# Transformer block with pooling, retention and product-key experts in split precision

A Trainium2 kernel in Tile, and a series of changes to it. Each change is traced through the code, then its result is given.

Weights arrive as a stream of chunks: `fill` issues DMAs from the sync queue into `raw` (or a pool given with the chunk), and `loaded` keeps them in order. An `ada` chunk is reduced on VectorE into one column of `self.mod`. A weight chunk is cut into two halves, and each is split by ScalarE and VectorE (or GpSimd) into a high and a low float32r part, so that `mm3` forms a product with three matmuls into one PSUM bank. `tick` runs queued side work, such as evacuation, squares and norms, between groups of eight contraction steps. Slots are passed on when a tile's last accessor is done, and the semaphores come from the recorded reads and writes of each tile.

## The inputs

The reference program's inputs, by name, type and shape:

~~~text
x: float32 [1, 512, 2048]
c: float32 [1, 2048]
positions: int32 [1, 512]
norm_mix_gain: float32 [1, 2048]
w_ada: float32 [1, 2048, 12288]
b_ada: float32 [1, 12288]
w_in: float32 [1, 2048, 18432]
pool_w: float32 [1, 4, 512, 512]
pool_scale: float32 [1, 2048]
ret_norm_gain: float32 [1, 4096]
w_branch_pool: float32 [1, 2048, 2048]
w_branch_ret: float32 [1, 4096, 2048]
w_out: float32 [1, 2048, 2048]
norm_ffn_gain: float32 [1, 2048]
peer_w_query: float32 [1, 2048, 2048]
peer_sub_keys: float32 [1, 8, 2, 128, 128]
peer_u: float32 [1, 16384, 2048]
peer_v: float32 [1, 16384, 2048]
final_norm_gain: float32 [2048]
~~~

## The kernel

This version passes the check below. Parts that the changes do not touch are left out, as marked.

~~~python
from contextlib import ExitStack
import numpy as np
import concourse.bass as bass
import concourse.tile as tile
from concourse import mybir
from concourse.masks import make_identity
FT = mybir.dt.float32
FR = mybir.dt.float32r
I32 = mybir.dt.int32
U32 = mybir.dt.uint32
AF = mybir.ActivationFunctionType
OP = mybir.AluOpType
AX = mybir.AxisListType
P = 128
T = 512
D = 2048
KT = D // P
TT = T // P
HEADS = 8
EPS = 1e-6
GC = 16
G = 8
NG = 128
ND = T - NG
GROUPS = (1, 3, 2, 0)
UP_ADA = (3, 3, 2, 2, 2, 2, 2, 0)
MIXES = (5, 11, 17, 23)
ADA_TURNS = {1: (0,), 2: (1,), 3: (2, 3), 4: (4,), 5: (5,), 6: (6, 7), 7: (8,), 8: (9,), 9: (10, 11), 10: (12,),
             11: (13,), 12: (14,), 13: (15,)}
MAGIC = 12582912.0
TWO_PI = 6.283185307179586476925
def _pieces(value, grids):
    out = []
    for g in grids:
        q = np.floor(value * 2.0 ** g) / 2.0 ** g
        out.append(float(q))
        value -= q
    out.append(float(np.float32(value)))
    return out
class Mixer:
    def __init__(self, ctx, tc, a):
        self.ctx, self.tc, self.nc, self.a = ctx, tc, tc.nc, a
        self.pools()
    def pool(self, name, bufs=1, **kw):
        return self.ctx.enter_context(self.tc.tile_pool(name=name, bufs=bufs, **kw))
    def pools(self):
        self.ps = self.pool("ps", 8, space=bass.MemoryType.PSUM)
        self.dram = self.pool("dr", 1, space=bass.MemoryType.DRAM)
        self.const = self.pool("const", 1)
        self.raw = self.pool("raw", 3)
        self.wh = self.pool("wh", 3)
        self.wl = self.pool("wl", 3)
        self.ring_scope = ExitStack()
        self.ring = self.ring_scope.enter_context(self.tc.tile_pool(name="ring", bufs=36))
    def bank(self, cols=T):
        b = self.ps.tile([P, T], FT, name="bank")
        return b[:, :cols] if cols != T else b
    def split(self, src, h, l, eng=None):
        nc = self.nc
        nc.scalar.copy(out=h, in_=src)
        (eng or nc.vector).tensor_tensor(out=l, in0=src, in1=h.bitcast(FT), op=OP.subtract)
    def ring_pair(self, src, cols=T):
        h = self.ring.tile([P, T], FR, name="act")
        l = self.ring.tile([P, T], FR, name="act")
        h, l = h[:, :cols], l[:, :cols]
        self.split(src, h, l)
        return h, l
    def mm3(self, out, w, x, start, stop):
        mm = self.nc.tensor.matmul
        mm(out, w[0], x[0], start=start, stop=False)
        mm(out, w[0], x[1], start=False, stop=False)
        mm(out, w[1], x[0], start=False, stop=stop)
    def stream(self, chunks):
        self.todo = list(chunks)
        self.loaded = []
        self.ready = []
        self.fill()
    ahead = 3
    low_engine = None
    low_turns = False
    converted = 1
    def fill(self):
        while self.todo and len(self.loaded) < self.ahead:
            src, consume, *pool = self.todo.pop(0)
            t = (pool[0] if pool else self.raw).tile([P, D], FT, name="rawc")
            dst = t if len(src.shape) == 2 else t.rearrange("p (e d) -> p e d", e=src.shape[1])
            self.nc.sync.dma_start(out=dst, in_=src)
            self.loaded.append([t, consume, 0])
    def consume(self):
        t, consume, _ = self.loaded.pop(0)
        consume(t)
        self.fill()
    def convert(self, eng=None, pair=None):
        while self.loaded and self.loaded[0][1] is not None:
            self.consume()
        if not self.loaded:
            return
        c = self.loaded[0]
        t, _, s = c
        h, l = (pair or self.next_pair)()
        if self.low_turns:
            self.low_engine = None if self.low_engine else self.nc.gpsimd
        self.split(t[:, s * 1024:(s + 1) * 1024], h, l, eng or self.low_engine)
        self.ready.append((h, l))
        c[2] += 1
        if c[2] == 2:
            self.loaded.pop(0)
            self.fill()
    extra_pair = None
    pairs_made = 0
    cycle = 4
    def pair_of(self, pool, other=None):
        return pool.tile([P, D // 2], FR, name="whc"), (other or pool).tile([P, D // 2], FR, name="wlc")
    def next_pair(self):
        self.pairs_made += 1
        if self.extra_pair and self.pairs_made % self.cycle >= 3:
            return self.extra_pair()
        return self.pair_of(self.wh, self.wl)
    def half(self):
        if not self.ready:
            self.convert()
        r = self.ready.pop(0)
        while self.loaded and len(self.ready) < self.converted:
            self.convert()
        return r
    def gemm_t(self, x, chunks=1, n=T):
        out = self.bank(n)
        total = 16 * chunks
        for k in range(total):
            if k % 8 == 0:
                h, l = self.half()
            s = slice((k % 8) * P, (k % 8 + 1) * P)
            self.mm3(out, (h[:, s], l[:, s]), x[k], k == 0, k == total - 1)
            if k % 8 == 7:
                self.tick()
        return out
    due = ()
    def after(self, n, fn):
        self.due = list(self.due) + [[n, fn]]
    def tick(self):
        run = []
        for d in self.due:
            d[0] -= 1
            if d[0] <= 0:
                run.append(d)
        self.due = [d for d in self.due if d[0] > 0]
        for d in run:
            d[1]()
    def flush(self):
        while self.due:
            self.tick()
    def ada(self, j):
        nc = self.nc
        def consume(t):
            nc.vector.scalar_tensor_tensor(
                out=t, in0=t, scalar=1.0, in1=self.cond, op0=OP.mult, op1=OP.mult,
                accum_out=self.mod[:, j:j + 1])
        return (self.a["w_ada"][j], consume)
    def mod_done(self, part):
        s = slice(part * KT, (part + 1) * KT)
        m = self.nc.vector.tensor_tensor
        m(out=self.mod[:, s], in0=self.mod[:, s], in1=self.bada[:, s], op=OP.add)
    def square(self, total, x, first, tmp, eng=None):
        nc = self.nc
        if first:
            nc.scalar.activation(out=total, in_=x, func=AF.Square)
            return
        q = tmp.tile([P, T], FT, name="sq")
        nc.scalar.activation(out=q, in_=x, func=AF.Square)
        (eng or nc.vector).tensor_tensor(out=total, in0=total, in1=q, op=OP.add)
    def warm_sqrt(self, after):
        t = self.const.tile([P, 1], FT, name="warm")
        self.nc.scalar.activation(out=t, in_=after, func=AF.Sqrt)
    def inv_rms(self, totals, pool, lo=0, hi=T):
        return self.spread(self.diagonals(self.token_rms(totals, pool, lo, hi), pool), lo)
    def token_rms(self, totals, pool, lo=0, hi=T):
        nc, n = self.nc, (hi - lo) // P
        ss = self.bank()
        for t in range(n):
            for i, x in enumerate(totals):
                nc.tensor.matmul(ss[:, t:t + 1], x[:, t * P:(t + 1) * P], self.ones[:, 0:1],
                                 start=i == 0, stop=i == len(totals) - 1)
        return self.newton(ss[:, :n], pool, 1.0 / D, [P, n], f"rm{lo}")
    def diagonals(self, r, pool):
        out = []
        for t in range(r.shape[1]):
            d = pool.tile([P, P], FT, name="diag", bufs=4)
            self.nc.vector.tensor_scalar(out=d, in0=self.ident, scalar1=r[:, t:t + 1], scalar2=None, op0=OP.mult)
            out.append(d)
        return out
    def spread(self, diagonals, lo=0):
        rb = self.bank()
        for t, d in enumerate(diagonals):
            self.nc.tensor.matmul(rb[:, lo + t * P:lo + (t + 1) * P], self.ones, d, start=True, stop=True)
        return rb
    def newton(self, ss, pool, scale, shape, name):
        nc = self.nc
        v = pool.tile(shape, FT, name=name + "v", bufs=1)
        r = pool.tile(shape, FT, name=name + "r", bufs=1)
        t = pool.tile(shape, FT, name=name + "t", bufs=1)
# ... lines 201 to 208 left out
    def constants(self):
        nc, a, c = self.nc, self.a, self.const
        self.ones = c.tile([P, P], FT, name="ones")
        nc.vector.memset(self.ones, 1.0)
        self.ident = c.tile([P, P], FT, name="ident")
        make_identity(nc, self.ident)
        self.iota = c.tile([P, P], FT, name="iota")
        nc.gpsimd.dma_start(out=self.iota, in_=a["iota"].to_broadcast([P, P]))
        self.mod = c.tile([P, 96], FT, name="mod")
        self.bada = c.tile([P, 96], FT, name="bada")
        self.gains = c.tile([P, 3, KT], FT, name="gains")
        self.rgain = c.tile([P, 32], FT, name="rgain")
        self.sc = c.tile([P, 2, KT], FT, name="sc")
        nc.scalar.dma_start(out=self.bada, in_=a["b_ada"])
        for i, n in enumerate(("norm_mix_gain", "pool_scale", "norm_ffn_gain")):
            (nc.gpsimd if i else nc.scalar).dma_start(out=self.gains[:, i, :], in_=a[n])
        nc.gpsimd.dma_start(out=self.rgain, in_=a["ret_norm_gain"])
    def condition(self, pool):
        self.cond = pool.tile([P, D], FT, name="cond")
        self.nc.sync.dma_start(out=self.cond, in_=self.a["c"].to_broadcast([P, D]))
        self.nc.scalar.activation(out=self.cond, in_=self.cond, func=AF.Silu)
    def scale_of(self, part, gain, slot, k=None):
        nc = self.nc
        s = slice(0, KT) if k is None else slice(k, k + 1)
        m = slice(part * KT + s.start, part * KT + s.stop)
        out = self.sc[:, slot, s]
        nc.vector.scalar_tensor_tensor(out=out, in0=self.mod[:, m], scalar=1.0, in1=self.gains[:, gain, s],
                                       op0=OP.add, op1=OP.mult)
    def start(self):
        nc, a = self.nc, self.a
        stt, tt = nc.vector.scalar_tensor_tensor, nc.vector.tensor_tensor
        self.u = self.dram.tile([KT, P, T], FT, name="u")
        self.rd = self.dram.tile([P, T], FT, name="rd")
        with ExitStack() as cs:
            tp = lambda n, b=1: cs.enter_context(self.tc.tile_pool(name=n, bufs=b))
            p1, cp, tmp, ap = tp("st1"), tp("cp"), tp("st2", 2), tp("st3", 3)
            with self.tc.manual_schedule():
                x = [p1.tile([P, 4, T], FT, name=f"x{i}") for i in range(4)]
                xk = [x[k // 4][:, k % 4, :] for k in range(KT)]
                def load(i):
                    nc.sync.dma_start(out=x[i], in_=a["x"][:, 4 * i:4 * i + 4, :])
                self.cond = cp.tile([P, D], FT, name="cond")
                nc.sync.dma_start(out=self.cond, in_=a["c"].to_broadcast([P, D]))
                nc.scalar.activation(out=self.cond, in_=self.cond, func=AF.Silu)
                load(0)
                one = cp.tile([P, KT], FT, name="one")
                nc.vector.tensor_scalar(out=one, in0=self.bada[:, KT:2 * KT], scalar1=1.0, scalar2=None, op0=OP.add)
                seq = []
                for k in range(KT):
                    seq.append((*self.ada(KT + k), ap))
                    if k % 2 == 0:
                        seq.append((a["w_up0"][k // 2], None))
                self.ahead = 5
                self.stream(seq + self.main_chunks(ap))
                load(1)
                banks = [self.bank() for _ in range(8)]
                self.hn, raws, scaled = [], [], []
                def weights():
                    t, consume, _ = self.loaded.pop(0)
                    assert consume is None
                    raws.extend([(t, 0), (t, 1)])
                    self.fill()
                def convert():
                    t, i = raws.pop(0)
                    pair = self.next_pair()
                    self.split(t[:, i * 1024:(i + 1) * 1024], *pair)
                    return pair
                def scale_in():
                    k = len(scaled)
                    self.consume()
                    o = self.sc[:, 0, k:k + 1]
                    stt(out=o, in0=self.mod[:, KT + k:KT + k + 1], scalar=one[:, k:k + 1],
                        in1=self.gains[:, 0, k:k + 1], op0=OP.add, op1=OP.mult)
                    scaled.append(o)
                def scale(k):
                    h = self.ring.tile([P, T], FR, name="act")
                    l = self.ring.tile([P, T], FR, name="act")
                    nc.scalar.mul(out=h, in_=xk[k], mul=scaled[k])
                    stt(out=l, in0=xk[k], scalar=scaled[k], in1=h.bitcast(FT), op0=OP.mult, op1=OP.subtract)
                    self.hn.append((h, l))
                scale_in()
                weights()
                pair = convert()
                scale(0)
                scale_in()
                for k in range(KT):
                    wh, wl = pair
                    if k + 1 < KT:
# ... lines 297 to 300 left out
                        if k + 2 < KT:
                            scale_in()
                    else:
                        self.convert()
                    for n in range(8):
                        s = slice(n * P, (n + 1) * P)
                        self.mm3(banks[n], (wh[:, s], wl[:, s]), self.hn[k], k == 0, k == KT - 1)
                    if k in (1, 4):
                        load(2 + k // 4)
                def evacuate(i, bank):
                    u = tmp.tile([P, T], FT, name="u")
                    nc.scalar.copy(out=u, in_=bank)
                    nc.gpsimd.dma_start(out=self.u[i], in_=u)
                total = cp.tile([P, T], FT, name="total")
                r = cp.tile([P, T], FT, name="r")
                found = []
                def spread():
                    nc.scalar.copy(out=r, in_=self.spread(found[1]))
                    nc.gpsimd.dma_start(out=self.rd, in_=r)
                def over_rms(k):
                    tt(out=xk[k], in0=xk[k], in1=r, op=OP.mult)
                evacuate(0, banks[0])
                evacuate(1, banks[1])
                for i in range(2, 8):
                    self.after(i // 2, lambda i=i: evacuate(i, banks[i]))
                for k in range(KT):
                    self.after(1 + k // 3, lambda k=k: self.square(total, xk[k], k == 0, tmp))
                self.after(6, lambda: self.warm_sqrt(self.ones[:, 0:1]))
                self.after(7, lambda: found.append(self.token_rms([total], cp)))
                self.after(8, lambda: found.append(self.diagonals(found[0], cp)))
                self.after(9, spread)
                for k in range(KT):
                    self.after(10 + k // 3, lambda k=k: over_rms(k))
                for n in range(8):
                    b = self.gemm_t(self.hn)
                    self.after(1, lambda b=b, n=n: evacuate(8 + n, b))
                assert len(self.ready) == 1 and len(self.loaded) > 1
                m = self.mod[:, :KT]
                tt(out=m, in0=m, in1=self.bada[:, :KT], op=OP.add)
                def shift(k):
                    if k % 4 == 0:
                        shift.z = ap.tile([P, 4, T], FT, name="rawc")
                    z = shift.z[:, k % 4, :]
                    h, l = self.hn[k]
                    nc.scalar.activation(out=z, in_=xk[k], func=AF.Identity, bias=self.mod[:, k:k + 1],
                                         scale=self.sc[:, 0, k:k + 1])
                    nc.vector.tensor_copy(out=h, in_=z)
                    tt(out=l, in0=z, in1=h.bitcast(FT), op=OP.subtract)
                a0 = self.ready.pop(0)
                t0 = self.loaded.pop(0)[0]
                t1 = self.loaded.pop(0)[0]
                raws[:] = [(t1, 0), (t0, 1), (t1, 1)]
                shift(0)
                shift(1)
                self.tick()
                b0 = convert()
                shift(2)
                shift(3)
                a1 = convert()
                for k in range(4, KT):
                    shift(k)
                self.fill()
                out = [self.bank(), self.bank()]
                def step(i, hf, kk, w):
                    k = hf * 8 + kk
                    s = slice(kk * P, (kk + 1) * P)
                    self.mm3(out[i], (w[0][:, s], w[1][:, s]), self.hn[k], k == 0, k == KT - 1)
                for kk in range(8):
                    step(0, 0, kk, a0)
                    step(1, 0, kk, b0)
                b1 = convert()
                for kk in range(4):
                    step(0, 1, kk, a1)
                for kk in range(4):
                    step(0, 1, 4 + kk, a1)
# ... lines 376 to 382 left out
    def rotary_tables(self, tmp):
        nc, a = self.nc, self.a
        ts, stt = nc.vector.tensor_scalar, nc.vector.scalar_tensor_tensor
        self.cos = self.trig.tile([P, T], FT, name="cos")
        self.sin = self.trig.tile([P, T], FT, name="sin")
        invf = self.const.tile([P, 1], FT, name="invf")
        nc.gpsimd.dma_start(out=invf, in_=a["inv_freq"])
        pos = tmp.tile([P, T], I32, name="rp2")
        nc.gpsimd.dma_start(out=pos, in_=a["positions"].to_broadcast([P, T]))
        yield
        c = _pieces(TWO_PI, (4, 11, 18))
        kk = _pieces(float(65536 - 10430 * np.longdouble("6.283185307179586476925286766559")), (4, 11, 18))
        r, h, n = self.sin, self.cos, tmp.tile([P, T], FT, name="rp1")
# ... lines 396 to 404 left out
        yield
        stt(out=n, in0=h, scalar=sum(kk), in1=r, op0=OP.mult, op1=OP.add)
        yield
        ts(out=n, in0=n, scalar1=1.0 / TWO_PI, scalar2=MAGIC, op0=OP.mult, op1=OP.add)
# ... lines 409 to 431 left out
    def main_chunks(self, pool):
        a = self.a
        first = []
        for i, n in enumerate(UP_ADA):
            first.append((a["w_up1"][i], None))
            first += [(*self.ada(k), pool) for k in range(sum(UP_ADA[:i]), sum(UP_ADA[:i + 1]))]
        seq = []
        for h in range(HEADS):
            seq += [a["w_q"][2 * h], a["w_q"][2 * h + 1], a["w_k"][2 * h], a["w_k"][2 * h + 1]]
            seq += [a["w_v"][4 * h + c] for c in range(4)]
            seq += [a["w_g"][4 * h + c] for c in range(4)]
        for i in range(2 * KT):
            seq.append(a["w_ap"][i] if i < KT else a["w_ar"][i - KT])
            if i in MIXES:
                seq.append(a["pool_w"][GROUPS[MIXES.index(i)]])
        seq = first + [(s, None) for s in seq]
        tail = []
        for part, w in ((2, a["w_bp"]), (3, a["w_br"][:KT]), (4, a["w_br"][KT:]), (5, a["w_o"])):
            for i in range(KT):
                tail.append((w[i], None))
                tail += [self.ada(part * KT + k) for k in ADA_TURNS.get(i, ())]
        for i in range(KT):
            tail.append((a["w_qy"][i], None))
        tail += [(a["ut"][e], None) for e in range(P)]
        for g in range(P // G):
            for q in range(4):
                for e in (g * G, g * G + 4):
                    src = a["v"][e * P:(e + 4) * P, q * T:(q + 1) * T]
                    tail.append((src.rearrange("(e p) d -> p e d", p=P), None))
        return seq + tail
    def pool_branch(self, cs):
        nc, a = self.nc, self.a
        self.mixed = self.dram.tile([KT, P, T], FT, name="mixed")
        PAD = 16
        tp = lambda n, b: cs.enter_context(self.tc.tile_pool(name=n, bufs=b))
        up, pk, ob, cp = tp("pu", 4), tp("pk", 8), tp("po", 2), tp("pc", 1)
        cnt = cp.tile([P, 4, PAD], FT, name="cnt")
        nc.gpsimd.dma_start(out=cnt, in_=a["inv_count"].to_broadcast([P, 4, PAD]))
        r = cp.tile([P, T], FT, name="r")
        nc.gpsimd.dma_start(out=r, in_=self.rd)
        pooled = [[] for _ in GROUPS]
        tt = nc.vector.tensor_tensor
        def window(turn, i):
            g = GROUPS[turn]
            raw = ob.tile([P, T], FT, name="raw")
            nc.gpsimd.dma_start(out=raw, in_=self.u[4 * turn + i])
            u = up.tile([P, PAD + T], FT, name="u")
            nc.vector.memset(u[:, :PAD], 0.0)
            tt(out=u[:, PAD:], in0=raw, in1=r, op=OP.mult)
            s = u
            for lvl in range(g + 1):
                w = 1 << lvl
                s2 = up.tile([P, PAD + T], FT, name="u")
# ... lines 485 to 488 left out
            q = ob.tile([P, T], FT, name="pq")
# ... lines 490 to 494 left out
            h = pk.tile([P, T], FR, name="ph")
            l = pk.tile([P, T], FR, name="pl")
            self.split(q, h, l)
            pooled[turn].append((h, l))
        def mix(turn):
# ... lines 500 to 507 left out
            for n in range(4):
                o = ob.tile([P, T], FT, name="pm")
# ... lines 510 to 513 left out
    def rope(self, b0, b1, hl, tmp):
        nc = self.nc
        tt = nc.vector.tensor_tensor
        for i, (x, y, op) in enumerate(((b0, b1, OP.subtract), (b1, b0, OP.add))):
            s = tmp.tile([P, T], FT, name="rp1")
            t = tmp.tile([P, T], FT, name="rp2")
            tt(out=s, in0=x, in1=self.cos, op=OP.mult)
            tt(out=t, in0=y, in1=self.sin, op=OP.mult)
            tt(out=s, in0=s, in1=t, op=op)
            self.split(s, hl[i][0], hl[i][1])
    def retention(self):
        nc, a = self.nc, self.a
        self.ret = self.dram.tile([32, P, T], FT, name="ret")
        with ExitStack() as cs:
            tp = lambda n, b=1: cs.enter_context(self.tc.tile_pool(name=n, bufs=b))
# ... lines 529 to 531 left out
            OFF = [0, 512, 896, 1152]
# ... lines 533 to 535 left out
            for h in range(HEADS):
                dec = dp.tile([P, T], FT, name="dec")
                nc.gpsimd.dma_start(out=dec, in_=a["decay"][h])
                q = [(qk.tile([P, T], FR, name=f"qh{i}"), qk.tile([P, T], FR, name=f"ql{i}")) for i in (0, 1)]
                k = [(qk.tile([P, T], FR, name=f"kh{i}"), qk.tile([P, T], FR, name=f"kl{i}")) for i in (0, 1)]
# ... lines 541 to 544 left out
                vh = [vp.tile([P, T], FR, name=f"vh{t}") for t in range(TT)]
                vl = [vp.tile([P, T], FR, name=f"vl{t}") for t in range(TT)]
# ... lines 547 to 558 left out
                sh = sd.tile([P, 1280], FR, name="sh")
                sl = sd.tile([P, 1280], FR, name="sl")
                for j in range(TT):
# ... lines 562 to 567 left out
                    s = tmp.tile([P, T], FT, name="rp1")
# ... lines 569 to 572 left out
                for i in range(4):
                    b = self.gemm_t(self.hn)
                    g = gp.tile([P, T], FT, name=f"g{i}")
# ... lines 576 to 578 left out
                mv = sm.tile([P, TT, 2], FT, name="mv")
                for i in range(TT):
# ... lines 581 to 584 left out
                    st = sm.tile([P, 6], FT, name="st")
# ... lines 586 to 590 left out
                for i in range(TT):
                    y = yp.tile([P, T], FT, name="yn")
# ... lines 593 to 595 left out
                def finish(h=h, yn=yn, gs=gs):
                    for d in range(4):
                        b = self.bank()
                        for i in range(TT):
                            nc.tensor.transpose(out=b[:, i * P:(i + 1) * P], in_=yn[i][:, d * P:(d + 1) * P], identity=self.ident)
                        o = op.tile([P, T], FT, name="ro")
                        j = 4 * h + d
                        nc.vector.scalar_tensor_tensor(out=o, in0=b, scalar=self.rgain[:, j:j + 1], in1=gs[d],
                                                       op0=OP.mult, op1=OP.mult)
                        nc.gpsimd.dma_start(out=self.ret[j], in_=o)
                pend = finish
            self.first_gate = self.gemm_t(self.hn)
            pend()
    def load_pairs(self, src, pool):
        out = []
        for k in range(KT):
            t = pool.tile([P, T], FT, name="ld", bufs=6)
            self.nc.gpsimd.dma_start(out=t, in_=src[k])
            out.append(self.ring_pair(t))
        return out
    def branches(self):
        nc, a = self.nc, self.a
        tt = nc.vector.tensor_tensor
        self.sig = self.dram.tile([2 * KT, P, T], FT, name="sig")
        self.x2 = self.dram.tile([KT, P, T], FT, name="x2")
        self.mix_scope = ExitStack()
        tp = lambda n, b=1: self.mix_scope.enter_context(self.tc.tile_pool(name=n, bufs=b, side='right'))
        cp, tmp = tp("cd"), tp("bt", 2)
        self.condition(cp)
        with ExitStack() as cs:
            window, mix = self.pool_branch(cs)
            work = [(t, i) for t in range(4) for i in range(4)]
            for j in range(2 * KT):
                if work and j % 6 < 4:
                    window(*work.pop(0))
                b = self.gemm_t(self.hn) if j else self.first_gate
                s = tmp.tile([P, T], FT, name="sg")
                nc.scalar.activation(out=s, in_=b, func=AF.Sigmoid)
                nc.gpsimd.dma_start(out=self.sig[j], in_=s)
                if j in MIXES:
                    mix(MIXES.index(j))
        mp, ld = tp("mg"), tp("ld", 4)
        m = [mp.tile([P, T], FT, name=f"m{i}") for i in range(KT)]
        for src, part in ((self.mixed, 0), (self.ret[0:KT], 1), (self.ret[KT:2 * KT], 2)):
            x = self.load_pairs(src, ld)
            for n in range(KT):
                s = ld.tile([P, T], FT, name="sgl")
                nc.gpsimd.dma_start(out=s, in_=self.sig[n + (KT if part else 0)])
                b = self.gemm_t(x)
                if part == 0:
                    tt(out=m[n], in0=b, in1=s, op=OP.mult)
                else:
                    tt(out=s, in0=b, in1=s, op=OP.mult)
                    tt(out=m[n], in0=m[n], in1=s, op=OP.add)
# ... lines 650 to 653 left out
        total = tmp.tile([P, T], FT, name="total", bufs=1)
        for n in range(KT):
            xt = ld.tile([P, T], FT, name="sgl")
            nc.gpsimd.dma_start(out=xt, in_=a["x"][:, n, :])
            b = self.gemm_t(x)
            nc.vector.scalar_tensor_tensor(out=m[n], in0=b, scalar=self.mod[:, 2 * KT + n:2 * KT + n + 1], in1=xt,
                                           op0=OP.mult, op1=OP.add)
            nc.gpsimd.dma_start(out=self.x2[n], in_=m[n])
            self.square(total, m[n], n == 0, tmp)
            if n == 12:
                self.warm_sqrt(total[:, 0:1])
            nc.scalar.mul(out=m[n], in_=m[n], mul=self.sc[:, 1, n:n + 1])
        self.mixed_out = m, total, tmp
    def feed(self):
        nc, tc = self.nc, self.tc
        m, total, tmp = self.mixed_out
        r = tmp.tile([P, T], FT, name="r", bufs=1)
        self.mod_done(5)
        self.g2row = self.dram.tile([1, D], FT, name="g2row")
        nc.scalar.dma_start(out=self.g2row.rearrange("o (k p) -> p (o k)", p=P), in_=self.mod[:, 5 * KT:6 * KT])
        self.ring_scope.close()
        self.convert(nc.gpsimd)
        rb = self.inv_rms([total], tmp)
        self.fn_scope = ExitStack()
        fp = self.fn_scope.enter_context(tc.tile_pool(name="fn", bufs=1, reuse_waits="tile"))
        self.fn = []
        self.extra_scope = ExitStack()
        extra = self.extra_scope.enter_context(tc.tile_pool(name="xw", bufs=1, reuse_waits="tile"))
        def unit(k):
            if k % 3 == 1:
                nc.gpsimd.tensor_tensor(out=m[k], in0=m[k], in1=r, op=OP.mult)
            else:
                nc.vector.tensor_tensor(out=m[k], in0=m[k], in1=r if k else rb, op=OP.mult)
            if k == 0:
                nc.scalar.copy(out=r, in_=rb)
        unit(0)
        for k in range(KT):
            h = fp.tile([P, T], FR, name=f"fh{k}")
            l = fp.tile([P, T], FR, name=f"fl{k}")
            sh = self.mod[:, 3 * KT + k:3 * KT + k + 1]
            nc.scalar.activation(out=h, in_=m[k], func=AF.Identity, bias=sh, scale=1.0)
            if k + 1 < KT:
                unit(k + 1)
            nc.vector.scalar_tensor_tensor(out=l, in0=m[k], scalar=sh, in1=h.bitcast(FT), op0=OP.add, op1=OP.subtract)
            self.fn.append((h, l))
            if k == 2:
                self.convert(nc.gpsimd)
            if k == 7:
                self.convert(nc.gpsimd, lambda: self.pair_of(extra))
        self.mix_scope.close()
    def query(self):
        nc, a, tc = self.nc, self.a, self.tc
        self.top_scope = ExitStack()
        fourth = self.top_scope.enter_context(tc.tile_pool(name="w4", bufs=1, reuse_waits="tile", side="right"))
        self.extra_pair = lambda: self.pair_of(fourth)
        tp = self.top_scope.enter_context(tc.tile_pool(name="top", bufs=1, reuse_waits="tile", side="right"))
        self.tv = [tp.tile([P, KT, 16], FT, name=f"tv{t}") for t in range(TT)]
        self.ti = [tp.tile([P, KT, 16], U32, name=f"ti{t}") for t in range(TT)]
        with ExitStack() as cs:
            kp = cs.enter_context(tc.tile_pool(name="kp", bufs=1, reuse_waits="tile"))
            qp = cs.enter_context(tc.tile_pool(name="qp", bufs=2, reuse_waits="tile"))
            first = self.gemm_two(self.fn)
            self.converted = 2
            keys = kp.tile([P, D], FT, name="keys")
            nc.scalar.dma_start(out=keys, in_=a["sub_keys"])
            ident = kp.tile([P, P], FR, name="identr")
            nc.scalar.copy(out=ident, in_=self.ident)
            self.fnat = self.dram.tile([P, D], FT, name="fnatd")
            def scores(j, q):
                sb = self.bank()
                for t in range(TT):
                    ts = slice(t * P, (t + 1) * P)
                    nc.tensor.matmul(sb[:, ts], q[:, ts], keys[:, j * P:(j + 1) * P], start=True, stop=True)
                def select(t):
                    rest = qp.tile([P, P], FT, name="rest")
                    self.top16(sb[:, t * P:(t + 1) * P], rest, self.tv[t][:, j, :], self.ti[t][:, j, :])
                for t in range(TT):
                    self.after(1 + t // 2, lambda t=t: select(t))
            def natural(k):
                b = self.bank(P)
                for i in (0, 1):
                    nc.tensor.matmul(b, self.fn[k][i][:, ND:], ident, start=i == 0, stop=i == 1)
                o = qp.tile([P, P], FT, name="fno")
                nc.scalar.copy(out=o, in_=b)
                nc.scalar.dma_start(out=self.fnat[:, k * P:(k + 1) * P], in_=o)
            def keep(j, b):
                q = qp.tile([P, T], FT, name="q")
                nc.scalar.copy(out=q, in_=b)
                self.after(1, lambda: scores(j, q))
# ... lines 743 to 752 left out
        def step(i, hf, kk, w):
            k = hf * 8 + kk
            s = slice(kk * P, (kk + 1) * P)
            self.mm3(banks[i], (w[0][:, s], w[1][:, s]), x[k], k == 0, k == KT - 1)
# ... lines 757 to 766 left out
    def top16(self, src, rest, vals, idx):
        nc = self.nc
        for i, x in ((0, src), (8, rest)):
            v = vals[:, i:i + 8]
            nc.vector.max(out=v, in_=x)
            nc.vector.max_index(out=idx[:, i:i + 8], in_max=v, in_values=x)
            if i == 0:
                nc.vector.match_replace(out=rest, in_to_replace=v, in_values=x, imm_value=-3.0e38)
    def route(self, t, pool):
        nc = self.nc
        H = 8
        tt = nc.vector.tensor_tensor
        mk = lambda shape, dt, name: pool.tile(shape, dt, name=name)
# ... lines 780 to 825 left out
    def scatter_gates(self, t, i1, i2, gate, tp, oh, gp):
# ... lines 827 to 831 left out
        tr = tp.tile([P, 4, P], FT, name="tr")
        gh = tp.tile([P, P], FR, name="gh")
        gl = tp.tile([P, P], FT, name="gl")
# ... lines 835 to 839 left out
        for q in range(P // 4 + 2):
            for bank, n in summed:
                r = n * 2 % GC
                if r == 0:
                    gs = gp.tile([P, P, GC], FT, name="gsc")
# ... lines 845 to 860 left out
            if q < P // 4:
                for u in range(4):
                    n = q * 4 + u
                    x = oh.tile([P, 2, P], FR, name="ohx")
                    y = oh.tile([P, P], FR, name="ohy")
                    d = oh.tile([P, P], FT, name="ohd", bufs=2)
# ... lines 867 to 875 left out
    def gather(self, src, pool, name, k):
        t = pool.tile([P, D], FT, name=name)
        self.nc.gpsimd.indirect_dma_start(out=t, out_offset=None, in_=src,
                                          in_offset=bass.IndirectOffsetOnAxis(ap=self.eidx[:, k:k + 1], axis=0))
        return t
    def experts_in(self):
        nc, a, tc = self.nc, self.a, self.tc
        self.ga = self.dram.tile([64, P, 2, ND], FT, name="ga")
        self.gd = self.dram.tile([ND // GC, P, P * GC], FT, name="gd")
        self.coef = self.const.tile([P, P], FT, name="coef")
        self.eidx = self.const.tile([P, P], I32, name="eidx")
        with ExitStack() as left:
            right = self.top_scope
            lp = lambda n, b=1: left.enter_context(tc.tile_pool(name=n, bufs=b, reuse_waits="tile"))
            rp_ = lambda n, b=1: right.enter_context(tc.tile_pool(name=n, bufs=b, reuse_waits="tile", side="right"))
            ap, up, gg = lp("ap", 2), lp("up", 3), lp("gg")
            rp, trp, oh, gp = rp_("rp"), rp_("trp"), rp_("oh", 7), rp_("gp")
            act = gg.tile([P, P], FT, name="act")
            gate = gg.tile([P, P], FT, name="ggate")
            fnat = gg.tile([P, D], FT, name="fnat")
# ... lines 896 to 898 left out
            def routes():
                i1, i2, g = yield from self.route(TT - 1, rp)
                ef = gg.tile([P, P], FT, name="ef")
                nc.vector.scalar_tensor_tensor(out=ef, in0=i1, scalar=128.0, in1=i2, op0=OP.mult, op1=OP.add)
                nc.vector.tensor_copy(out=self.eidx, in_=ef)
                nc.vector.tensor_copy(out=gate, in_=g)
                routed.append(None)
                for t in range(ND // P):
                    r = yield from self.route(t, rp)
                    scattering.append(self.scatter_gates(t, *r, trp, oh, gp))
            def scatters():
                for t in range(ND // P):
                    while len(scattering) <= t:
                        yield
                    yield from scattering[t]
# ... lines 914 to 929 left out
            R, S, U = routes(), scatters(), gathers()
            count = [0]
            def step():
                n = count[0]
                count[0] += 1
                if scattering:
                    self.low_turns, self.low_engine = False, None
                odd, e = n % 2, n // 2
                if not routed or not scattering:
                    next(R, None)
                if routed and (not odd or n % 16 == 15):
                    next(U, None)
                if odd and scattering:
                    next(S, None)
                if n % 4 == 1 and scattering:
                    next(R, None)
                if n == 2 * P - 8:
                    assert next(R, None) is None and next(S, None) is None
                    self.extra_pair, self.converted = None, 1
                    right.close()
                    self.open_out()
                if n >= 2 * P - 4:
                    self.gate_in(2)
            self.tick = step
            dense = [(h[:, :ND], l[:, :ND]) for h, l in self.fn]
            for e in range(P):
                if e % 2 == 0:
                    o = ap.tile([P, 2, ND], FT, name="gao")
# ... lines 958 to 965 left out
    def open_out(self):
        self.out_scope = ExitStack()
        tp = lambda n, b=1: self.out_scope.enter_context(self.tc.tile_pool(name=n, bufs=b, reuse_waits="tile", side="right"))
        self.gl, self.ld = tp("gld"), tp("ald", 4)
        self.gated, self.loads = [], []
        self.group = 0
        self.load_group()
    def load_group(self):
# ... lines 974 to 977 left out
        gt = self.gl.tile([P, ND // GC, G, GC], FT, name="gt")
        nc.sync.dma_start(out=gt, in_=self.gd.rearrange("c p (i t) -> p c i t", t=GC)[:, :, g * G:(g + 1) * G, :])
        for q in range(G // 2):
            at = self.ld.tile([P, 2, ND], FT, name="at")
# ... lines 982 to 984 left out
    def gate_in(self, n):
        for _ in range(min(n, len(self.loads))):
            z, gt = self.loads.pop(0)
            zv = z.rearrange("p (c t) -> p c t", t=GC)
            self.nc.gpsimd.tensor_tensor(out=zv, in0=zv, in1=gt, op=OP.mult)
            self.gated.append(z)
    def experts_out(self):
        nc, a, tc = self.nc, self.a, self.tc
        NT, NGR = ND // P, P // G
        with ExitStack() as cs:
            tp = lambda n, b=1: cs.enter_context(tc.tile_pool(name=n, bufs=b, reuse_waits="tile"))
            pp, ac, vp, more = tp("pp", 2), tp("ac"), tp("vp", 3), tp("w5", 2)
            self.extra_pair, self.cycle, self.converted = lambda: self.pair_of(more), 5, 2
            acc = [ac.tile([P, D], FT, name=f"acc{t}") for t in range(NT)]
            accg = ac.tile([P, D], FT, name="accg")
# ... lines 1000 to 1015 left out
            def halves(n):
                for _ in range(n):
                    if self.gated:
                        i = len(pairs) % G
                        h = pp.tile([P, ND], FR, name=f"ph{i}")
                        l = pp.tile([P, ND], FR, name=f"pl{i}")
                        self.split(self.gated.pop(0), h, l)
                        pairs.append((h, l))
            xs, lines = [], {}
            def load(q):
                xt = vp.tile([P, 4, T], FT, name="vrow")
                nc.sync.dma_start(out=xt, in_=self.x2[4 * q:4 * q + 4].rearrange("k p t -> p k t"))
                xs.append(xt)
            def load_lines():
                g = self.gl.tile([P, ND // GC, G, GC], FT, name="gt").rearrange("p a b c -> p (a b c)")[:, :D]
                nc.sync.dma_start(out=g, in_=self.g2row.to_broadcast([P, D]))
                for q in range(4):
                    w = self.ld.tile([P, 2, ND], FT, name="at").rearrange("p a b -> p (a b)")[:, :T]
                    nc.sync.dma_start(out=w, in_=a["final_row"][:, cut(q)].to_broadcast([P, T]))
                    lines[q] = g[:, cut(q)], w
            ss = ac.tile([P, TT, 4], FT, name="ssq")
            tiles = acc + [accg]
            cut = lambda q: slice(q * T, (q + 1) * T)
            def squares(t, q):
                j = ac.tile([P, T], FT, name="junk")
                nc.scalar.activation(out=j, in_=tiles[t][:, cut(q)], func=AF.Square, accum_out=ss[:, t, q:q + 1])
            def gate(q):
                for t in range(TT):
                    o = tiles[t][:, cut(q)]
                    nc.gpsimd.tensor_tensor(out=o, in0=o, in1=lines[q][0], op=OP.mult)
# ... lines 1046 to 1055 left out
            def finish(t, q, bank):
                o = acc[t][:, cut(q)]
                m = ac.tile([P, T], FT, name="last")
                tt(out=m, in0=bank, in1=lines[q][0], op=OP.mult)
                tt(out=o, in0=o, in1=m, op=OP.add)
                squares(t, q)
                gained(t, q, nc.vector if q == 3 else nc.gpsimd)
            def gained(t, q, eng):
                o = tiles[t][:, cut(q)]
                eng.tensor_tensor(out=o, in0=o, in1=lines[q][1], op=OP.mult)
            def put(t):
                s = ac.tile([P, 1], FT, name=f"s{t}")
# ... lines 1068 to 1076 left out
            def add_up(g, q, banks):
                for t in range(NT):
                    o = acc[t][:, cut(q)]
                    if g == 0:
                        nc.scalar.copy(out=o, in_=banks[t])
                    else:
                        tt(out=o, in0=o, in1=banks[t], op=OP.add)
# ... lines 1084 to 1163 left out
    def cols(w):
        k, n = w.shape
        return np.ascontiguousarray(w.reshape(k // P, P, n // P, P).transpose(2, 1, 0, 3)).reshape(n // P, P, k)
    def vec(v):
        return np.ascontiguousarray(v.reshape(-1, P).T)
# ... lines 1169 to 1211 left out
def kernel(**inputs):
# ... lines 1213 to 1217 left out
    for name, v in arrays.items():
        a[name] = nc.dram_tensor(f"in_{name}_dram", v.shape, mybir.dt.from_np(v.dtype), kind="ExternalInput").ap()
    a["out"] = nc.dram_tensor("out_0_dram", (T, D), FT, kind="ExternalOutput").ap()
# ... lines 1221 to 1227 left out
~~~

## The check

Each version is built for the chip and then run in the instruction-level simulator with its race detector on. The run must end, and the outputs must be finite and agree with the reference within bounds. A version can fail by a data race (a PSUM bank conflict among them), a semaphore race, a deadlock, NaN or inf, wrong values, a read of memory that it has not written, or a refusal by the build. The simulator fills memory that was never written with NaN and refuses most reads of bytes that still belong to an earlier tile. Tile gives a tile its slot at its first write; tiles of one tag take their slots in the order in which the code first writes them, while other ready work may be reordered; a deadlock over slots is found when the kernel is built.

## Change 1, to the kernel above

This one passes the check and is taken as given; a later change starts from it.

~~~diff
--- before.py
+++ after.py
@@ -51,7 +51,7 @@
         self.wh = self.pool("wh", 3)
         self.wl = self.pool("wl", 3)
         self.ring_scope = ExitStack()
-        self.ring = self.ring_scope.enter_context(self.tc.tile_pool(name="ring", bufs=36))
+        self.ring = self.ring_scope.enter_context(self.tc.tile_pool(name="ring", bufs=38))
     def bank(self, cols=T):
         b = self.ps.tile([P, T], FT, name="bank")
         return b[:, :cols] if cols != T else b
@@ -73,6 +73,17 @@
     def stream(self, chunks):
         self.todo = list(chunks)
         self.loaded = []
+        self.ready = []
+        self.fill()
+    def begin(self, chunks, *between):
+        (s0, c0, p0), (s1, c1), *self.todo = chunks
+        t0, t1 = p0.tile([P, D], FT, name="rawc"), self.raw.tile([P, D], FT, name="rawc")
+        self.nc.sync.dma_start(out=t0, in_=s0)
+        between[0]()
+        self.nc.sync.dma_start(out=t1[:, :D // 2], in_=s1[:, :D // 2])
+        between[1]()
+        self.nc.sync.dma_start(out=t1[:, D // 2:], in_=s1[:, D // 2:])
+        self.loaded = [[t0, c0, 0], [t1, c1, 0]]
         self.ready = []
         self.fill()
     ahead = 3
~~~

## Change 2, on top of change 1

~~~diff
--- before.py
+++ after.py
@@ -23,10 +23,11 @@
 NG = 128
 ND = T - NG
 GROUPS = (1, 3, 2, 0)
-UP_ADA = (3, 3, 2, 2, 2, 2, 2, 0)
+EARLY_ADA = 3
+UP_ADA = (2, 2, 2, 2, 2, 2, 1, 0)
 MIXES = (5, 11, 17, 23)
-ADA_TURNS = {1: (0,), 2: (1,), 3: (2, 3), 4: (4,), 5: (5,), 6: (6, 7), 7: (8,), 8: (9,), 9: (10, 11), 10: (12,),
-             11: (13,), 12: (14,), 13: (15,)}
+ADA_TURNS = {2: (0,), 3: (1,), 4: (2,), 5: (3, 4), 6: (5,), 7: (6, 7), 8: (8,), 9: (9, 10), 10: (11,), 11: (12,),
+             12: (13, 14), 13: (15,)}
 MAGIC = 12582912.0
 TWO_PI = 6.283185307179586476925
 def _pieces(value, grids):
@@ -256,21 +257,23 @@
             with self.tc.manual_schedule():
                 x = [p1.tile([P, 4, T], FT, name=f"x{i}") for i in range(4)]
                 xk = [x[k // 4][:, k % 4, :] for k in range(KT)]
-                def load(i):
-                    nc.sync.dma_start(out=x[i], in_=a["x"][:, 4 * i:4 * i + 4, :])
+                def load(i, lo=0, hi=4):
+                    nc.sync.dma_start(out=x[i][:, lo:hi, :], in_=a["x"][:, 4 * i + lo:4 * i + hi, :])
                 self.cond = cp.tile([P, D], FT, name="cond")
                 nc.sync.dma_start(out=self.cond, in_=a["c"].to_broadcast([P, D]))
                 nc.scalar.activation(out=self.cond, in_=self.cond, func=AF.Silu)
-                load(0)
                 one = cp.tile([P, KT], FT, name="one")
                 nc.vector.tensor_scalar(out=one, in0=self.bada[:, KT:2 * KT], scalar1=1.0, scalar2=None, op0=OP.add)
                 seq = []
                 for k in range(KT):
                     seq.append((*self.ada(KT + k), ap))
+                    if k == KT - 2:
+                        seq.append((*self.ada(0), ap))
                     if k % 2 == 0:
                         seq.append((a["w_up0"][k // 2], None))
+                seq += [(*self.ada(k), ap) for k in range(1, EARLY_ADA)]
                 self.ahead = 5
-                self.stream(seq + self.main_chunks(ap))
+                self.begin(seq + self.main_chunks(ap), lambda: load(0, 0, 1), lambda: load(0, 1, 4))
                 load(1)
                 banks = [self.bank() for _ in range(8)]
                 self.hn, raws, scaled = [], [], []
@@ -297,6 +300,8 @@
                     nc.scalar.mul(out=h, in_=xk[k], mul=scaled[k])
                     stt(out=l, in0=xk[k], scalar=scaled[k], in1=h.bitcast(FT), op0=OP.mult, op1=OP.subtract)
                     self.hn.append((h, l))
+                total = cp.tile([P, T], FT, name="total")
+                squared = lambda k: range(2 * (k - 13), 2 * (k - 12)) if k > 12 else ()
                 scale_in()
                 weights()
                 pair = convert()
@@ -313,6 +318,10 @@
                             scale_in()
                     else:
                         self.convert()
+                    if k in (12, 14):
+                        self.consume()
+                    for i in squared(k):
+                        self.square(total, xk[i], i == 0, tmp)
                     for n in range(8):
                         s = slice(n * P, (n + 1) * P)
                         self.mm3(banks[n], (wh[:, s], wl[:, s]), self.hn[k], k == 0, k == KT - 1)
@@ -355,7 +364,10 @@
                     h, l = self.hn[k]
                     nc.scalar.activation(out=z, in_=xk[k], func=AF.Identity, bias=self.mod[:, k:k + 1],
                                          scale=self.sc[:, 0, k:k + 1])
-                    nc.vector.tensor_copy(out=h, in_=z)
+                    if k % 2:
+                        nc.scalar.copy(out=h, in_=z)
+                    else:
+                        nc.vector.tensor_copy(out=h, in_=z)
                     tt(out=l, in0=z, in1=h.bitcast(FT), op=OP.subtract)
                 a0 = self.ready.pop(0)
                 t0 = self.loaded.pop(0)[0]
@@ -368,10 +380,9 @@
                 shift(2)
                 shift(3)
                 a1 = convert()
-                for k in range(4, KT):
+                out = [self.bank(), self.bank()]
+                for k in range(4, 11):
                     shift(k)
-                self.fill()
-                out = [self.bank(), self.bank()]
                 def step(i, hf, kk, w):
                     k = hf * 8 + kk
                     s = slice(kk * P, (kk + 1) * P)
@@ -380,6 +391,9 @@
                     step(0, 0, kk, a0)
                     step(1, 0, kk, b0)
                 b1 = convert()
+                for k in range(11, KT):
+                    shift(k)
+                self.fill()
                 for kk in range(4):
                     step(0, 1, kk, a1)
                 for kk in range(4):
@@ -445,7 +459,8 @@
         first = []
         for i, n in enumerate(UP_ADA):
             first.append((a["w_up1"][i], None))
-            first += [(*self.ada(k), pool) for k in range(sum(UP_ADA[:i]), sum(UP_ADA[:i + 1]))]
+            lo = EARLY_ADA + sum(UP_ADA[:i])
+            first += [(*self.ada(k), pool) for k in range(lo, lo + n)]
         seq = []
         for h in range(HEADS):
             seq += [a["w_q"][2 * h], a["w_q"][2 * h + 1], a["w_k"][2 * h], a["w_k"][2 * h + 1]]
@@ -667,13 +682,13 @@
             xt = ld.tile([P, T], FT, name="sgl")
             nc.gpsimd.dma_start(out=xt, in_=a["x"][:, n, :])
             b = self.gemm_t(x)
-            nc.vector.scalar_tensor_tensor(out=m[n], in0=b, scalar=self.mod[:, 2 * KT + n:2 * KT + n + 1], in1=xt,
+            nc.vector.scalar_tensor_tensor(out=xt, in0=b, scalar=self.mod[:, 2 * KT + n:2 * KT + n + 1], in1=xt,
                                            op0=OP.mult, op1=OP.add)
-            nc.gpsimd.dma_start(out=self.x2[n], in_=m[n])
-            self.square(total, m[n], n == 0, tmp)
+            nc.gpsimd.dma_start(out=self.x2[n], in_=xt)
+            self.square(total, xt, n == 0, tmp)
             if n == 12:
                 self.warm_sqrt(total[:, 0:1])
-            nc.scalar.mul(out=m[n], in_=m[n], mul=self.sc[:, 1, n:n + 1])
+            nc.scalar.mul(out=m[n], in_=xt, mul=self.sc[:, 1, n:n + 1])
         self.mixed_out = m, total, tmp
     def feed(self):
         nc, tc = self.nc, self.tc
~~~

The change starts the stream through `begin`, moves three `ada` chunks earlier, adds early squares, splits the `shift` work, and sums the residual in `xt`. Two things are to be checked: whether each `consume`, `weights` and `convert` call finds its own kind of chunk at the head of `loaded`, and whether `shift` rewrites each `hn[k]` before the `step` that reads it.

`begin` takes `ada(16)` and `w_up0[0]`, and its lambdas load row 0 and rows 1 to 3 of `x[0]`. `ada(0)` stands between `ada(30)` and `w_up0[7]`. At `k` = 12 `scale_in` has run 2 + 13 = 15 times, through `ada(30)`, so the added `self.consume()` takes `ada(0)` and leaves `w_up0[7]` at the head. At `k` = 13 the 16th `scale_in` takes `ada(31)`. At `k` = 14 the added call takes `ada(1)`, and `self.convert()` at `k` = 15 drains `ada(2)` before it splits `w_up1[0]`. `range(lo, lo + n)` then covers 3 to 15, so each call meets its own kind.

`shift(0)` to `shift(10)` stand before the steps with `a0` and `b0`, which read `hn[0]` to `hn[7]`. `shift(11)` to `shift(15)` stand before the steps with `a1`, which read `hn[8]` to `hn[15]`. Every rewrite precedes its reader.

The loop's squares fill one `total`. The second tile of that tag gets the single slot after the last of them, starts at `k == 0` and collects all sixteen itself.

Verdict: it passes the check.

Result: the version passed the check.

## Change 3, on top of change 2

~~~diff
--- before.py
+++ after.py
@@ -331,7 +331,6 @@
                     u = tmp.tile([P, T], FT, name="u")
                     nc.scalar.copy(out=u, in_=bank)
                     nc.gpsimd.dma_start(out=self.u[i], in_=u)
-                total = cp.tile([P, T], FT, name="total")
                 r = cp.tile([P, T], FT, name="r")
                 found = []
                 def spread():
@@ -343,14 +342,14 @@
                 evacuate(1, banks[1])
                 for i in range(2, 8):
                     self.after(i // 2, lambda i=i: evacuate(i, banks[i]))
+                for k in range(6, KT):
+                    self.after(1 + (k - 6) // 3, lambda k=k: self.square(total, xk[k], False, tmp))
+                self.after(4, lambda: self.warm_sqrt(self.ones[:, 0:1]))
+                self.after(5, lambda: found.append(self.token_rms([total], cp)))
+                self.after(6, lambda: found.append(self.diagonals(found[0], cp)))
+                self.after(7, spread)
                 for k in range(KT):
-                    self.after(1 + k // 3, lambda k=k: self.square(total, xk[k], k == 0, tmp))
-                self.after(6, lambda: self.warm_sqrt(self.ones[:, 0:1]))
-                self.after(7, lambda: found.append(self.token_rms([total], cp)))
-                self.after(8, lambda: found.append(self.diagonals(found[0], cp)))
-                self.after(9, spread)
-                for k in range(KT):
-                    self.after(10 + k // 3, lambda k=k: over_rms(k))
+                    self.after(8 + k // 2, lambda k=k: over_rms(k))
                 for n in range(8):
                     b = self.gemm_t(self.hn)
                     self.after(1, lambda b=b, n=n: evacuate(8 + n, b))
@@ -459,8 +458,7 @@
         first = []
         for i, n in enumerate(UP_ADA):
             first.append((a["w_up1"][i], None))
-            lo = EARLY_ADA + sum(UP_ADA[:i])
-            first += [(*self.ada(k), pool) for k in range(lo, lo + n)]
+            first += [(*self.ada(k), pool) for k in range(sum(UP_ADA[:i]), sum(UP_ADA[:i + 1]))]
         seq = []
         for h in range(HEADS):
             seq += [a["w_q"][2 * h], a["w_q"][2 * h + 1], a["w_k"][2 * h], a["w_k"][2 * h + 1]]
@@ -682,13 +680,13 @@
             xt = ld.tile([P, T], FT, name="sgl")
             nc.gpsimd.dma_start(out=xt, in_=a["x"][:, n, :])
             b = self.gemm_t(x)
-            nc.vector.scalar_tensor_tensor(out=xt, in0=b, scalar=self.mod[:, 2 * KT + n:2 * KT + n + 1], in1=xt,
+            nc.vector.scalar_tensor_tensor(out=m[n], in0=b, scalar=self.mod[:, 2 * KT + n:2 * KT + n + 1], in1=xt,
                                            op0=OP.mult, op1=OP.add)
-            nc.gpsimd.dma_start(out=self.x2[n], in_=xt)
-            self.square(total, xt, n == 0, tmp)
+            nc.gpsimd.dma_start(out=self.x2[n], in_=m[n])
+            self.square(total, m[n], n == 0, tmp)
             if n == 12:
                 self.warm_sqrt(total[:, 0:1])
-            nc.scalar.mul(out=m[n], in_=xt, mul=self.sc[:, 1, n:n + 1])
+            nc.scalar.mul(out=m[n], in_=m[n], mul=self.sc[:, 1, n:n + 1])
         self.mixed_out = m, total, tmp
     def feed(self):
         nc, tc = self.nc, self.tc
~~~

The change continues the early `total` with earlier norm ticks, drops the `EARLY_ADA` offset in `main_chunks`, and builds the residual in `m[n]` again. Two things are to be checked: whether the `ada` chunks write every one of the first `KT` columns of `self.mod` before `shift` reads them, and whether the `x2` DMA and `square` read `m[n]` before `nc.scalar.mul` overwrites it.

`seq` carries `ada(0)` and then `ada(k)` for `k` = 1 and 2. `main_chunks` now takes `range(sum(UP_ADA[:i]), sum(UP_ADA[:i + 1]))`, and `UP_ADA` is `(2, 2, 2, 2, 2, 2, 1, 0)`, whose sum is 13. So it issues `ada(0)` to `ada(12)`: columns 0 to 2 are computed twice, and 13, 14 and 15 belong to neither list. The other `ada` chunks of `seq` are `ada(16)` to `ada(31)`, and the tail of `main_chunks` starts at part 2, column 32.

After the eight `gemm_t` calls, `m = self.mod[:, :KT]` is read by `tt(out=m, in0=m, in1=self.bada[:, :KT], op=OP.add)`. That read spans 16 columns, of which 13 are written and 3 are not. It stands before `shift(0)`, so it breaks ahead of the `bias` reads. On a chip the shift of blocks 13 to 15 would use leftover bytes.

In the residual loop the `x2` DMA and `square` read `m[n]` in front of the in-place `nc.scalar.mul`, and the write waits for recorded earlier readers. That place holds.

Verdict: it reads memory that it has not written, or goes out of bounds.

Result: the version read memory that it had not written, or went out of bounds.

~~~text
RuntimeError: Attempt to read data for sbuf tensor mod_84 (id: 9) accessed memory that's partially uninitialized
~~~

## Change 4, on top of change 2

~~~diff
--- before.py
+++ after.py
@@ -331,7 +331,6 @@
                     u = tmp.tile([P, T], FT, name="u")
                     nc.scalar.copy(out=u, in_=bank)
                     nc.gpsimd.dma_start(out=self.u[i], in_=u)
-                total = cp.tile([P, T], FT, name="total")
                 r = cp.tile([P, T], FT, name="r")
                 found = []
                 def spread():
@@ -343,14 +342,14 @@
                 evacuate(1, banks[1])
                 for i in range(2, 8):
                     self.after(i // 2, lambda i=i: evacuate(i, banks[i]))
+                for k in range(6, KT):
+                    self.after(1 + (k - 6) // 3, lambda k=k: self.square(total, xk[k], False, tmp))
+                self.after(4, lambda: self.warm_sqrt(self.ones[:, 0:1]))
+                self.after(5, lambda: found.append(self.token_rms([total], cp)))
+                self.after(6, lambda: found.append(self.diagonals(found[0], cp)))
+                self.after(7, spread)
                 for k in range(KT):
-                    self.after(1 + k // 3, lambda k=k: self.square(total, xk[k], k == 0, tmp))
-                self.after(6, lambda: self.warm_sqrt(self.ones[:, 0:1]))
-                self.after(7, lambda: found.append(self.token_rms([total], cp)))
-                self.after(8, lambda: found.append(self.diagonals(found[0], cp)))
-                self.after(9, spread)
-                for k in range(KT):
-                    self.after(10 + k // 3, lambda k=k: over_rms(k))
+                    self.after(8 + k // 2, lambda k=k: over_rms(k))
                 for n in range(8):
                     b = self.gemm_t(self.hn)
                     self.after(1, lambda b=b, n=n: evacuate(8 + n, b))
@@ -364,10 +363,7 @@
                     h, l = self.hn[k]
                     nc.scalar.activation(out=z, in_=xk[k], func=AF.Identity, bias=self.mod[:, k:k + 1],
                                          scale=self.sc[:, 0, k:k + 1])
-                    if k % 2:
-                        nc.scalar.copy(out=h, in_=z)
-                    else:
-                        nc.vector.tensor_copy(out=h, in_=z)
+                    nc.vector.tensor_copy(out=h, in_=z)
                     tt(out=l, in0=z, in1=h.bitcast(FT), op=OP.subtract)
                 a0 = self.ready.pop(0)
                 t0 = self.loaded.pop(0)[0]
~~~

The change continues the early `total` at block 6 with earlier norm ticks, and copies every `h` in `shift` on VectorE. Two things are to be checked: whether `total` holds all sixteen squares, each once, before `token_rms` and `r` is filled before `over_rms`, and whether each `h` copy is ordered after the write of `z` and before the subtraction and `step` that read it.

`squared(k)` puts blocks 0 to 5 into the one `total` during `k` = 13, 14 and 15, the first by overwriting. The queued lambdas add blocks 6 to 15, with `1 + (k - 6) // 3` running from tick 1 to tick 4. Sixteen blocks are in, none twice, when `token_rms` runs at tick 5. `diagonals` follows at tick 6, and `spread` fills `r` at tick 7. The first `over_rms` is at `8 + 0 // 2` = 8 and the last at 15, one tick before the eight `gemm_t` calls end.

In `shift`, ScalarE writes `z`, VectorE copies `z` into `h`, and VectorE then forms `l` from `z` and `h`. The last pair is a read-after-write on one engine; the Trainium skill's page "VectorE: DVE Perf Modes" states that the drain between operations does not protect it and a semaphore does. The reads and writes of `z` and `h` are recorded per tile, so that wait is generated for every `k`, as is the one across engines. `step` reads `self.hn[k]` after its `shift` in the code, so its matmuls wait on both writes.

Verdict: it passes the check.

Result: the version passed the check.
